# A change to a kernel

A Trainium2 kernel in Tile. Each change is traced through the code before it is run; then its result is given, and at the end why.

## The inputs

From the reference program:

~~~python
D_MODEL = 1024
BATCH = 1
SEQ = 256
DEPTH = 2
N_EVEN = (DEPTH + 1) // 2
N_ODD = DEPTH // 2
D_FF = 2816
N_MOD = 9
EPS = 1e-6
ATT_HEADS = 4
ATT_QK_DIM = 64
ATT_V_DIM = 2 * ATT_QK_DIM
QK_COLS = ATT_HEADS * 2 * ATT_QK_DIM
ATT_WIDTH = ATT_HEADS * ATT_V_DIM
Q_BLOCK = 128
POOL_WINDOWS = (2, 4, 8, 16)
POOL_GROUPS = len(POOL_WINDOWS)
POOL_WIDTH = D_MODEL // 2
POOL_GROUP_DIM = POOL_WIDTH // POOL_GROUPS
AB_IN_WIDTH = 2 * QK_COLS + ATT_WIDTH + POOL_WIDTH
MIX_WIDTH = ATT_WIDTH + POOL_WIDTH
CONV_WIDTH = D_MODEL
CONV_K = 3
DEPTH_2 = 1
ROPE_THETA = 500000.0
NORM_EPS = 1e-6
MLA_HEADS = 8
MLA_NOPE = 64
MLA_ROPE = 32
MLA_V = 64
KV_LORA = 4 * MLA_V
Q_LORA = 3 * KV_LORA
ATTN_Q_BLOCK = 128
MOBA_HEADS = 8
MOBA_HD = 64
MOBA_ROT = MOBA_HD // 4
MOBA_BLOCK = 256
MOBA_TOPK = 3
MOBA_Q_CHUNK = 32
N_GROUPS = 4
EXPERTS_PER_GROUP = 8
N_EXPERTS = N_GROUPS * EXPERTS_PER_GROUP
EXPERT_TOPK = 2
EXPERT_FF = 256
EXPERT_BLOCK = 256
IN_WIDTH = sum(IN_SPLITS)
def setup_inputs(seed=0):
    out = dict(first_inputs(seed))
    for name, value in second_inputs(seed + 1).items():
        if name != "x":
            out[name + "_2"] = value
    return out
def setup_inputs(seed=0):
    import zlib
    import numpy as np
    out = dict(_drawn_inputs(seed))
    spreads = {}
    factors = {'qk_norm_g': 3.026,
     'lambda_q1': 8.0,
     'attn_norm_2': 8.0,
     'q_norm_2': 8.0,
     'kv_norm_2': 8.0,
     'ffn_norm_2': 4.344,
     'b_router_group_2': 7.728,
     'b_router_expert_2': 8.0,
     'final_norm_2': 2.805}
    for name, (base, spread) in spreads.items():
        noise = np.random.default_rng([zlib.crc32(name.encode()), seed]).standard_normal(out[name].shape)
        drawn = base * np.exp(spread * noise) if base else spread * noise
        out[name] = jnp.asarray(drawn.astype(out[name].dtype))
    for name, factor in factors.items():
        out[name] = (out[name] * factor).astype(out[name].dtype)
    return out
~~~

## The kernel

This version passes the check below. Parts that the changes do not touch are left out, as marked.

~~~python
import itertools
from contextlib import ExitStack
import concourse.bass as bass
import concourse.tile as tile
from concourse import mybir
F32 = mybir.dt.float32
F32R = mybir.dt.float32r
BF16 = mybir.dt.bfloat16
I32 = mybir.dt.int32
AF = mybir.ActivationFunctionType
ALU = mybir.AluOpType
AX = mybir.AxisListType
PSUM = bass.MemoryType.PSUM
P = 128
D = 1024
T = 256
NF = 11
EPS = 1e-6
NRAW = 2
NW = 2
CAP = 32
NEG = -1.0e30
BIG = 64.0
VEC = {}
# ... lines 25 to 28 left out
    VEC[_n] = (_o, _w)
    _o += _w
NVEC = _o
CST = {}
# ... lines 33 to 36 left out
NCST = _o
class K:
    def __init__(self, tc, A, out, dbg=None):
        self.tc, self.nc, self.A, self.out, self.dbg = tc, tc.nc, A, out, dbg or {}
        self.last_dma = self.mark = None
        self.ring = self.wring = self.acc_rest = None
        self.cut = 1024
        self.turns, self.turn = {}, 0
        self.pre = []
    def debug(self, name, t):
        if name in self.dbg:
            self.nc.sync.dma_start(self.dbg[name], t)
    def build(self):
        with ExitStack() as ctx:
            tc = self.tc
            e = ctx.enter_context
            self.cp = e(tc.tile_pool(name="cp", bufs=1))
            self.raw = e(tc.tile_pool(name="raw", bufs=NRAW))
            self.wp = e(tc.tile_pool(name="wp", bufs=NW))
            self.rp = e(tc.tile_pool(name="rp", bufs=1))
            self.m8p = e(tc.tile_pool(name="m8p", bufs=2))
            self.tp = e(tc.tile_pool(name="tp", bufs=8))
            self.sp = e(tc.tile_pool(name="sp", bufs=3))
            self.pacc = e(tc.tile_pool(name="pacc", bufs=2, space=PSUM))
            self.pgu = e(tc.tile_pool(name="pgu", bufs=3, space=PSUM))
            self.pmi = e(tc.tile_pool(name="pmi", bufs=1, space=PSUM))
            self.body()
    def t1(self, dt=F32):
        return self.tp.tile([P, T], dt, tag="t1", name="t1", bufs=8)
    def t2(self, dt=F32):
        return self.tp.tile([P, 2 * T], dt, tag="t2", name="t2", bufs=4)
    def pp(self, dt=F32):
        return self.tp.tile([P, D], dt, tag="pp", name="pp", bufs=2)
    def m8(self, dt=F32, tag="m8"):
        t = self.m8p.tile([P, 8, T], dt, tag=tag, name="m8")
        return t[:, 0:4, :], t[:, 4:8, :]
    def gap_begin(self, a, b):
        nc = self.nc
        xa = self.rp.tile([P, 2, 8, T + 2], F32R, tag="xa", name="xa")
        aH, aL = xa[:, 0], xa[:, 1]
        nc.scalar.copy(aH[:, :, T:T + 1], b.unsqueeze(2))
        nc.vector.tensor_tensor(aH[:, :, T + 1:T + 2], b.unsqueeze(2), aH[:, :, T:T + 1].bitcast(F32), op=ALU.subtract)
        return {"a": a, "b": b, "aH": aH, "aL": aL}
    def gap_chunk(self, n, k):
        nc = self.nc
        g = n["a"][:, k:k + 1]
        nc.scalar.activation(n["aH"][:, k, :T], self.xT[:, k, :], AF.Copy, scale=g)
        nc.vector.scalar_tensor_tensor(n["aL"][:, k, :T], self.xT[:, k, :], g, n["aH"][:, k, :T].bitcast(F32),
                                       op0=ALU.mult, op1=ALU.subtract)
    def gap_pair(self, src0, src1, n, parts=1):
        if "rb" not in n:
            steps = self.gap_rows(n)
            return self.pair(src0, src1, n["aH"], n["aL"], T + 2, lambda k: k in (0, 3, 5, 7) and next(steps, None))
        if "h" not in n:
            n["h"], n["todo"] = self.h_tiles(), iter(range(8))
        def chunk(k):
            k = next(n["todo"]) if k % parts == 0 else None
            if k is not None:
                self.h_chunk(k, n["h"], n["rb"], n["a"], n["b"], True)
        return self.pair(src0, src1, n["aH"], n["aL"], T + 2, chunk, False)
    def gap_rows(self, n):
        yield
        ev = self.stat_rows(n["stat"])
        yield
        r = self.rsqrt(self.stat_cols(*ev)[:, :2], D)
        yield
        ps = self.bcast(r)
        n["rb"] = self.tp.tile([P, T], F32, tag="rb", name="rb", bufs=1)
        self.nc.scalar.copy(n["rb"], ps[:, :T])
        yield
# ... lines 107 to 119 left out
    def gap_fin(self, n, ps):
        nc = self.nc
        col = self.small(1, tag="gc")
        nc.vector.tensor_reduce(col, ps[:, T:T + 2], AX.X, ALU.add)
        t = self.t1()
        nc.vector.tensor_tensor(t, ps[:, :T], n["rb"], op=ALU.mult)
        return t, col
    def a4(self, dt=F32):
        return self.tp.tile([P, 4, T], dt, tag="a4", name="a4", bufs=2)
    def small(self, w, dt=F32, tag="s"):
        return self.sp.tile([P, w], dt, tag=f"{tag}{w}", name=f"sm{w}")
    def acc2(self):
        self.acc_rest = None
        return self.pacc.tile([P, 2, 512], F32, tag="acc", name="acc")
    def acc(self):
        if self.acc_rest is not None:
            t, self.acc_rest = self.acc_rest, None
            return t
        t = self.acc2()
        self.acc_rest = t[:, 1]
        return t[:, 0]
    def gu(self):
        return self.pgu.tile([P, 512], F32, tag="gu", name="gu")
    def mi(self):
        return self.pmi.tile([P, 512], F32, tag="mi", name="mi")
    def set_ring(self, raw, wsp):
        self.ring, self.wring = raw, wsp
    def oldest(self, kinds):
        seen, best = {}, None
        for k in kinds:
            q = k if isinstance(k, str) else k[0]
            n = seen[q] = seen.get(q, -1) + 1
            t = self.turns.get((q, n), -1)
            if best is None or t < best[0]:
                best = t, (q, n), k
        self.turns[best[1]] = self.turn = self.turn + 1
        return best[2]
    def slot(self):
        kind = self.oldest(self.ring)
        return self.tile8(kind, "raw") if isinstance(kind, str) else kind[1]
    def tile8(self, kind, name):
        pool = {"raw": self.raw, "m8": self.m8p, "m8b": self.m8p, "wh": self.wp, "wl": self.wp, "u": self.tp}.get(kind, self.rp)
        return pool.tile([P, 2048], F32, tag=kind, name=name, **({"bufs": 1} if kind == "u" else {}))
    def load(self, src, n=2048):
        r = self.slot()
        src = src if isinstance(src, list) else [src]
        m = n // len(src)
        for i, s in enumerate(src):
            d = r[:, i * m:i * m + m]
            self.dma(d if len(s.shape) == 2 else d.rearrange("p (f d) -> p f d", f=s.shape[1]), s)
        return r
    def dma(self, dst, src):
        d = self.nc.sync.dma_start(dst, src)
        self.after(d, self.last_dma)
        self.last_dma = d
    def after(self, b, a):
        if a is not None:
            self.tc.add_manual_dep(b.ins, a.ins.name, mybir.DependencyInfo(
                mybir.DependencyClass.NoSync, mybir.DependencyReason.DATA), reason="order")
    def two(self, kind, dt, name):
        return self.rp.tile([P, 2, 8 * (T + 2) if kind == "xa" else 2048], dt, tag=kind, name=name)
    def both(self, kind, name):
        return self.two(kind, F32R, name).rearrange("p z (k t) -> p z k t", k=8)
    def split(self, src, nk, n):
        r = self.load(src, nk * n)
        kind = self.oldest(self.wring)
        if kind != "w":
            t = self.two(kind, F32R, "wx")
            wh, wl = t[:, 0, :2048], t[:, 1, :2048]
        else:
            wh = self.wp.tile([P, 2048], F32R, tag="wh", name="wh")
            wl = self.wp.tile([P, 2048], F32R, tag="wl", name="wl")
        w = nk * n
        for lo in range(0, w, self.cut):
            c = slice(lo, min(lo + self.cut, w))
            self.nc.scalar.copy(wh[:, c], r[:, c])
            self.nc.vector.tensor_tensor(wl[:, c], r[:, c], wh[:, c].bitcast(F32), op=ALU.subtract)
        v = lambda t: t[:, :w].rearrange("p (k n) -> p k n", k=nk)
        return v(wh), v(wl)
    def mm3(self, out, wh, wl, xh, xl, start, stop):
        mm = self.nc.tensor.matmul
        mm(out, wh, xh, start=start, stop=False, skip_group_check=True)
        mm(out, wh, xl, start=False, stop=False, skip_group_check=True)
        mm(out, wl, xh, start=False, stop=stop, skip_group_check=True)
    def mm2(self, out, wh, wl, x2, start, stop):
        mm = self.nc.tensor.matmul
        mm(out.rearrange("p (z t) -> p z t", z=2), wh, x2, start=start, stop=False, skip_group_check=True)
        mm(out[:, :T], wl, x2[:, 0], start=False, stop=stop, skip_group_check=True)
    def v(self, name, i=0, n=None):
        o, w = VEC[name]
        return self.vec[:, o + i:o + i + (w - i if n is None else n)]
    def k(self, name, i=0, n=None):
        o, w = CST[name]
        return self.cst[:, o + i:o + i + (w - i if n is None else n)]
    def mod_col(self, l, i):
        return self.sp.tile([P, 8], F32, tag=f"mod{i}", name="col", bufs=2)
    def bias(self, l, i):
        o = VEC["b_ada"][0] + (l * 9 + i) * 8
        return self.vec[:, o:o + 8]
    def rows_to_col(self, ps, l, i):
        ev = self.t1()
        self.nc.vector.tensor_copy(ev, ps[:, :T])
        return self.ev_to_col(ev, l, i)
    def ev_to_col(self, ev, l, i):
        nc = self.nc
        pt = self.gu()
        for h in range(2):
            nc.tensor.transpose(pt[:, h * P:h * P + P], ev[:, h * P:h * P + P], self.ident)
        col = self.mod_col(l, i)
        src = pt[:, :T].rearrange("p (h j z) -> p h j z", h=2, j=4)[:, :, :, 0]
        nc.vector.tensor_tensor(col.rearrange("p (j h) -> p h j", h=2), src, self.bias(l, i).rearrange("p (j h) -> p h j", h=2), op=ALU.add)
        return col
    def gemv_mm(self, l, i, ps):
        nc = self.nc
        for t in range(4):
            g = self.load(self.A["w_ada"][l * 9 + i - 2, t]).rearrange("p (k n) -> p k n", k=2)
            for kk in range(2):
                k = 2 * t + kk
                for j in range(4):
                    nc.tensor.matmul(ps[32 * j:32 * j + 32, :T], self.cpad[:, k, :], g[:, kk, T * j:T * j + T],
                                     start=(k == 0), stop=(k == 7), skip_group_check=True,
                                     tile_position=(0, 32 * j))
            yield
    def gemv_pieces(self, l, i, res):
        ps = self.gu()
        yield from self.gemv_mm(l, i, ps)
        res[(l, i)] = self.rows_to_col(ps, l, i)
    def gemv_steps(self, l, i, res):
        nc = self.nc
        acc = self.tile8("u", "gacc")[:, :D]
        for t in range(4):
            g = self.load(self.A["w_ada"][l * 9 + i - 2, t]).rearrange("p (k n) -> p k n", k=2)
            for kk in range(2):
                k = 2 * t + kk
                c = self.cpad[:, k, 0:1]
                if k == 0:
                    d = nc.vector.tensor_scalar(acc, g[:, kk, :], c, None, op0=ALU.mult)
                else:
                    d = nc.vector.scalar_tensor_tensor(acc, g[:, kk, :], c, acc, op0=ALU.mult, op1=ALU.add)
                self.after(d, self.mark)
            if t == 3:
                ps = self.gu()
                for j in range(4):
                    nc.tensor.matmul(ps[32 * j:32 * j + 32, :T], self.ones[:, :32], acc[:, T * j:T * j + T],
                                     start=True, stop=True, skip_group_check=True, tile_position=(0, 32 * j))
                ev = self.tp.tile([P, T], F32, tag="gev", name="gev", bufs=1)
                nc.vector.tensor_copy(ev, ps[:, :T])
                yield
                res[(l, i)] = self.ev_to_col(ev, l, i)
            else:
                yield
# ... lines 271 to 288 left out
    def scale_col(self, l, n, col):
        a = self.sp.tile([P, 8], F32, tag="acol", name="acol", bufs=4)
        self.nc.vector.scalar_tensor_tensor(a, col, 1.0, self.v("norm_g", (l * 3 + n) * 8, 8), op0=ALU.add, op1=ALU.mult)
        return a
    def sq_add(self, src, stat):
        if len(stat) == 3:
            self.sq_sum(stat, 0, 2)
        s = self.tp.tile([P, 512], F32, tag="sq", name="sq", bufs=3)
        self.nc.scalar.activation(s, src, AF.Square)
        stat.append(s)
    def sq_sum(self, stat, lo, hi):
        if lo == 0:
            self.st = self.mi()
        for n in range(lo, hi):
            j = n % 4
            self.nc.tensor.matmul(self.st[32 * j:32 * j + 32, :T], self.ones[:, :32], stat[n // 2][:, (n % 2) * T:(n % 2) * T + T],
                                  start=(n < 4), stop=True, skip_group_check=True, tile_position=(0, 32 * j))
    def stat_rows(self, stat):
        n = 2 * len(stat)
        self.sq_sum(stat, 2 if n > 6 else 0, n)
        rows = 32 * min(n, 4)
        ev = self.t1()
        self.nc.vector.tensor_copy(ev[:rows], self.st[:rows, :T])
        return ev, rows
    def stat_cols(self, ev, rows):
        cs = self.mi()
        for tt in range(2):
            self.nc.tensor.matmul(cs[:, tt:tt + 1], ev[:rows, tt * P:tt * P + P], self.k("first")[:rows],
                                  start=(tt == 0), stop=True, skip_group_check=True)
        return cs
    def col_sum(self, stat):
        return self.stat_cols(*self.stat_rows(stat))
    def rsqrt(self, st, n, w=2):
        nc = self.nc
        ms = self.small(w)
        nc.vector.tensor_scalar(ms, st, 1.0 / n, EPS, op0=ALU.mult, op1=ALU.add)
        r = self.small(w, tag="r")
        self.pow = nc.gpsimd.tensor_tensor(r, ms, self.mhalf[:, :w], op=ALU.pow)
        return r
    def bcast(self, rcol, ps=None):
        ps = self.mi() if ps is None else ps
        for tt in range(2):
            self.nc.tensor.transpose(ps[:, tt * P:tt * P + P], rcol[:, tt:tt + 1].to_broadcast([P, P]), self.ident)
        return ps
    def h_tiles(self):
        self.h2 = self.both("h", "h")
        return self.h2[:, 0], self.h2[:, 1]
    def rstd_rows(self, stat):
        return self.bcast(self.rsqrt(self.col_sum(stat)[:, :2], D))
    def h_chunk(self, k, h, rb, a, b, pool=False):
        nc = self.nc
        hH, hL = h
        t, f = self.t1(), self.t1()
        (nc.gpsimd if pool else nc.vector).tensor_tensor(t, self.xT[:, k, :], rb[:, :T], op=ALU.mult)
        if k % 2 == 0:
            nc.scalar.activation(hH[:, k, :], t, AF.Identity, bias=b[:, k:k + 1], scale=a[:, k:k + 1])
            nc.vector.tensor_scalar(f, t, a[:, k:k + 1], b[:, k:k + 1], op0=ALU.mult, op1=ALU.add)
        else:
            nc.scalar.activation(f, t, AF.Identity, bias=b[:, k:k + 1], scale=a[:, k:k + 1])
            nc.scalar.copy(hH[:, k, :], f)
        nc.vector.tensor_tensor(hL[:, k, :], f, hH[:, k, :].bitcast(F32), op=ALU.subtract)
    def split_act(self, src, oH, oL):
        nc = self.nc
        nc.scalar.copy(oH, src)
        return nc.vector.tensor_tensor(oL, src, oH.bitcast(F32), op=ALU.subtract)
    def add_res(self, d, srcs, g, stat, nxt=None):
        nc = self.nc
        for j in range(2):
            x = self.xT[:, 2 * d + j, :]
            if g is None:
                nc.vector.tensor_tensor(x, srcs[j], x, op=ALU.add)
            else:
                nc.vector.scalar_tensor_tensor(x, srcs[j], g[:, 2 * d + j:2 * d + j + 1], x, op0=ALU.mult, op1=ALU.add)
        self.sq_add(self.xT[:, 2 * d:2 * d + 2, :].rearrange("p a b -> p (a b)"), stat)
        if nxt is not None:
            for j in range(2):
                self.gap_chunk(nxt, 2 * d + j)
    def ffn(self, l, j, n, steps, count, done, ready=None):
        nc = self.nc
        points = iter([1] * 9 + [1, 0] * 3 + [0, 1] * 3 if count > 1 else [1, 0] * 7)
        parts = []
        ring = self.ring[:NRAW + 1]
        def advance():
            for _ in range(next(points, 0)):
                next(steps, None)
        for p in range(NF):
# ... lines 375 to 384 left out
            if gap or p == 0:
                if gap:
                    pss = self.gap_pair(g, u, n, 2)
                else:
                    pss = self.pair(g, u, *n["h"], T, lambda k: [ready(i) for i in {0: (0, 1, 2), 2: (3,)}.get(k, ())])
                    self.set_ring(ring, self.wring)
                for f in range(2):
                    s = self.t1()
                    if gap:
                        tg, cg = self.gap_fin(n, pss[f])
                        nc.scalar.activation(s, tg, AF.Silu, bias=cg[:, 0:1])
                        tu, cu = self.gap_fin(n, pss[2 + f])
                        nc.vector.scalar_tensor_tensor(a2[:, f], tu, cu[:, 0:1], s, op0=ALU.add, op1=ALU.mult)
                    else:
                        nc.scalar.activation(s, pss[f][:, :T], AF.Silu)
                        nc.vector.tensor_tensor(a2[:, f], s, pss[2 + f][:, :T], op=ALU.mult)
            else:
                first = p == (1 if ready else 3)
                if first:
                    xa = self.two("xa", F32, "raw")
                    self.turns[("xa0", 0)] = self.turns[("xa1", 0)] = self.turn
                    self.set_ring(ring + [("xa0", xa[:, 0, :2048]), ("xa1", xa[:, 1, :2048])], self.wring)
                if p >= 2:
                    self.cut = 2048
                w = self.split(g, 8, T), self.split(u, 8, T)
                for f in range(2):
                    ps = self.acc2()
                    c = slice(f * P, f * P + P)
                    for z, (wh, wl) in enumerate(w):
                        for k in range(8):
                            self.mm2(ps[:, z], wh[:, k, c], wl[:, k, c], self.h2[:, :, k, :], start=(k == 0), stop=(k == 7))
                    y = self.t2().rearrange("p (z t) -> p z t", z=2)
                    nc.scalar.copy(y, ps[:, :, T:])
                    nc.vector.tensor_tensor(y, y, ps[:, :, :T], op=ALU.add)
# ... lines 419 to 424 left out
                advance()
        stat, nxt, late = [], None, []
        pairs = [(p, min(p + 2, NF)) for p in range(0, NF, 2)]
        def residual(k, ps):
            x = self.xT[:, k, :]
            for z in range(2):
                nc.vector.scalar_tensor_tensor(x, ps[:, z * T:z * T + T], hg[:, k:k + 1], x, op0=ALU.mult, op1=ALU.add)
        def after(k):
            if nxt is not None:
                self.gap_chunk(nxt, k)
            if k % 2:
                self.sq_add(self.xT[:, k - 1:k + 1, :].rearrange("p a b -> p (a b)"), stat)
        for h in range(2):
            accs = [self.acc() if h == 0 or d > 1 else self.gu() for d in range(4)]
            todo = pairs if h == 0 else pairs[:3] + pairs[-1:] + pairs[3:-1]
            for i, (lo, hi) in enumerate(todo):
                m = 2 * (hi - lo)
                src = [self.A["ffn_wd"][l, j, p].rearrange("k (f d) -> k f d", f=2)[:, :, 512 * h:512 * h + 512] for p in range(lo, hi)]
                wh, wl = self.split(src, m, 512)
                for d in range(4):
                    c = slice(d * P, d * P + P)
                    for q in range(m):
                        self.mm2(accs[d], wh[:, q, c], wl[:, q, c], parts[lo + q // 2][:, q % 2],
                                 start=(i == q == 0), stop=(i == len(todo) - 1 and q == m - 1))
                    if late:
                        residual(*late.pop(0))
                if h == 1 and 0 < i < 5:
                    after(i - 1)
                advance()
            if h == 0:
                gate, nxt = done()
                self.set_ring(ring, self.wring)
                hg = self.sp.tile([P, 8], F32, tag="hg", name="hg", bufs=2)
                nc.vector.tensor_scalar(hg, gate, 0.5, None, op0=ALU.mult)
                residual(0, accs[0])
                residual(1, accs[1])
                late += [(2, accs[2]), (3, accs[3])]
            else:
                for _ in steps:
                    pass
                for d in range(4):
                    residual(4 + d, accs[d])
                    after(4 + d)
        self.cut = 1024
        if nxt is None:
            return {"stat": stat}
        nxt["stat"] = stat
        return nxt
    def proj_pieces(self, src, nk, cols, xH, xL, evac):
        wh, wl = self.split(src, nk, cols)
        ps = self.gu()
        for f in range(cols // P):
            for k in range(nk):
                self.mm3(ps[:, f * T:f * T + T], wh[:, k, f * P:f * P + P], wl[:, k, f * P:f * P + P],
                         xH[:, k, :], xL[:, k, :], start=(k == 0 and f == 0), stop=(k == nk - 1))
            if f == cols // P - 1:
                evac(ps)
            yield
    def proj(self, src, nk, cols, xH, xL):
        got = []
        for _ in self.proj_pieces(src, nk, cols, xH, xL, got.append):
            pass
        return got[0]
    def tok_pieces(self, src, nk, cols, xH, xL, evac):
        wh, wl = self.split(src, nk, cols)
        ps = self.gu()
        for tt in range(2):
            c = slice(tt * P, tt * P + P)
            for k in range(nk):
                self.mm3(ps[:, tt * cols:tt * cols + cols], xH[:, k, c], xL[:, k, c], wh[:, k, :], wl[:, k, :],
                         start=(k == 0 and tt == 0), stop=(k == nk - 1))
            if tt == 1:
                evac(ps)
            yield
    def proj_tok(self, src, nk, cols, xH, xL):
        got = []
        for _ in self.tok_pieces(src, nk, cols, xH, xL, got.append):
            pass
        return got[0]
    def outproj(self, name, nk, x, g, order=None, nxt=None, then=None):
        order = list(range(nk)) if order is None else order
        self.set_ring(self.ring, ["w"])
        stat = []
        for d in range(4):
# ... lines 509 to 525 left out
    def mixer0(self, n, filler, steps, res):
# ... lines 527 to 537 left out
        def stats(q):
            st = self.mi()
            for tt in range(2):
                for hd in range(4):
                    o = tt * 8 + hd * 2
                    nc.tensor.matmul(st[:, o:o + 2], q[:, hd, tt * P:tt * P + P], self.k("blk"),
                                     start=True, stop=True, skip_group_check=True)
            return self.rsqrt(st[:, 0:16], 64, 16)
        pss = self.gap_pair(A["w_in_ab"][2], A["w_in_ab"][3], n)
        self.set_ring(self.ring, ["w", "w", "xa"])
        hH, hL = n["h"]
        for i in range(4):
            t, c = self.gap_fin(n, pss[i])
# ... lines 551 to 555 left out
        def u_evac(i):
            def f(ps):
                nc.scalar.copy(uT[:, 2 * i:2 * i + 2, 16:], ps.rearrange("p (a b) -> p a b", a=2))
            return f
# ... lines 560 to 564 left out
        def v_evac(i):
            def f(ps):
                nc.scalar.copy(vt.rearrange("p (t a) b -> p t (a b)", t=2)[:, :, i * T:i * T + T],
                               ps.rearrange("p (t b) -> p t b", t=2))
            return f
# ... lines 570 to 595 left out
        def pool(g):
            cur = uT[:, g, :]
            for i in range(g + 1):
                s = 1 << i
                nx = self.t2()[:, :272]
                nc.gpsimd.memset(nx[:, 0:16], 0.0)
                nc.vector.tensor_tensor(nx[:, 16:], cur[:, 16:], cur[:, 16 - s:272 - s], op=ALU.add)
                cur = nx
            nc.vector.tensor_tensor(cur[:, 16:32], cur[:, 16:32], self.k("corr", g * 16, 16), op=ALU.mult)
            nc.vector.scalar_tensor_tensor(dT[:, g, :], cur[:, 16:], 1.0 / (2 << g), uT[:, g, 16:], op0=ALU.mult, op1=ALU.subtract)
        def pool_mm(g):
            ps = self.gu()
            nc.tensor.matmul(ps[:, :T], pw[:, g * P:g * P + P], dT[:, g, :], start=True, stop=True)
            sc = self.v("pool_scale", g, 1)
            nc.scalar.activation(mixH[:, 4 + g, :], ps[:, :T], AF.Copy, scale=sc)
            nc.vector.scalar_tensor_tensor(mixL[:, 4 + g, :], ps[:, :T], sc, mixH[:, 4 + g, :].bitcast(F32),
                                           op0=ALU.mult, op1=ALU.subtract)
        def pools(*gs):
            for g in gs:
                pool(g)
                pool_mm(g)
                yield
# ... lines 618 to 668 left out
        def chain(*gs):
            for g in gs:
                yield from g
        def ahead():
            self.set_ring(self.ring, ["w"])
            self.pre.append(self.split(A["w_out_ab"][0], 8, T))
            yield
# ... lines 676 to 683 left out
    def pipeline(heads, fill, n=1):
        live, todo = [], list(heads)
        while live or todo:
            if todo:
                live.append(todo.pop(0))
            live = [h for h in live if next(h, "end") != "end"]
            for _ in range(n):
                next(fill, None)
    def mixer1(self, n, steps):
        nc, A = self.nc, self.A
        o = VEC["conv_w"][0]
        for d in range(4):
# ... lines 696 to 718 left out
            for a in range(2):
                k = 2 * d + a
                w = [self.vec[:, o + j * 8 + k:o + j * 8 + k + 1] for j in range(3)]
                y = self.t1()
                nc.scalar.activation(y, vp[:, a, 0:T], AF.Copy, scale=w[0])
                nc.vector.scalar_tensor_tensor(y, vp[:, a, 1:T + 1], w[1], y, op0=ALU.mult, op1=ALU.add)
                nc.vector.scalar_tensor_tensor(y, vp[:, a, 2:T + 2], w[2], y, op0=ALU.mult, op1=ALU.add)
                ys.append(y)
            if d == 0:
                ps1 = self.gap_pair(A["w_in_c"][0], A["w_in_c"][5], n)
                hH, hL = n["h"]
                self.set_ring(self.ring, ["w", "w", "xa"])
                mix = self.both("mix", "mix")
                mixH, mixL = mix[:, 0], mix[:, 1]
# ... lines 733 to 735 left out
            else:
                pb = self.proj(A["w_in_c"][d], 8, T, hH, hL)
            for a in range(2):
                if d > 0:
# ... lines 740 to 745 left out
    def scores(self, sc, qs, ks):
        nc = self.nc
        for tt in range(2):
            n, o = P * (tt + 1), P * tt
            for z in range(2):
                nc.tensor.matmul(sc[z][:, o:o + n], qs[z][:, tt * P:tt * P + P], ks[z][:, :n],
                                 start=(tt == 0), stop=False, skip_group_check=True)
        for z in range(2):
            for tt in range(2):
                o = P * tt + P * tt
                nc.tensor.matmul(sc[z][:, o:o + P], self.identb, self.maskb, start=False, stop=True, skip_group_check=True)
    def attend(self, c, qs, ks, scol, sconst, vt, out):
# ... lines 758 to 768 left out
        else:
            v = lambda t: t.rearrange("p (z t) -> p z t", z=2)
            nc.vector.scalar_tensor_tensor(v(nm), v(mx), -1.0, scol.unsqueeze(1).to_broadcast([P, 2, 2]), op0=ALU.mult, op1=ALU.mult)
        sm = self.small(4, tag="sum")
        pb = self.pp()
        ri = self.small(4, tag="ri")
        for z in range(2):
            p = pb[:, 384 * z:384 * z + 384]
            for tt in range(2):
                i = 2 * z + tt
                nc.scalar.activation(p[:, part[tt]], sc[z][:, part[tt]], AF.Exp, bias=nm[:, i:i + 1],
                                     scale=sconst if scol is None else scol[:, tt:tt + 1], accum_out=sm[:, i:i + 1])
        for z in range(2):
            p = pb[:, 384 * z:384 * z + 384]
# ... lines 783 to 792 left out
            w = self.t2()
            nc.scalar.copy(w[:, :384], wt[:, :384])
            ws.append(w)
        yield
        po = self.mi()
        for i, (cols, r) in enumerate(((slice(0, T), slice(0, T)), (slice(P, T), slice(T, T + P)))):
            for z in range(2):
                hd = 2 * c + z
                nc.tensor.matmul(po[64 * z:64 * z + 64, cols], vt[:, i, hd * 64:hd * 64 + 64], ws[z][:, r],
                                 start=(i == 0), stop=(i == 1), skip_group_check=True)
        nc.scalar.copy(out[:, c, :], po[:, :T])
        yield
    def block2(self, stat):
        nc, A = self.nc, self.A
        hH, hL = self.h_tiles()
        o = VEC["attn_norm"][0]
        for k in range(8):
            g = self.vec[:, o + k:o + k + 1]
            nc.scalar.activation(hH[:, k, :], self.xT[:, k, :], AF.Copy, scale=g)
            nc.vector.scalar_tensor_tensor(hL[:, k, :], self.xT[:, k, :], g, hH[:, k, :].bitcast(F32), op0=ALU.mult, op1=ALU.subtract)
        rope = self.slot()
        self.dma(rope[:, :1024], A["rope"])
        rt = self.a4()
        nc.gpsimd.tensor_copy(rt[:, 0:2, :].rearrange("p a b -> p (a b)"), rope[:, 0:512])
        rcol = self.rsqrt(self.col_sum(stat)[:, :2], D)
        pb = self.bcast(rcol)
        rb = self.tp.tile([P, T], F32, tag="rb", name="rb", bufs=1)
        nc.vector.tensor_copy(rb, pb[:, :T])
        for i in range(2):
            nc.vector.tensor_tensor(rt[:, 2 + i, :], rope[:, 512 + i * T:768 + i * T], rb, op=ALU.mult)
        cq = self.both("mix", "cq")
        cqH, cqL = cq[:, 0], cq[:, 1]
        def comp(i, norm, H, L, sq):
            ps = self.proj(A["w_in"][i], 8, T, hH, hL)
            for a in range(2):
                g = self.v(norm[0], norm[1] + a, 1)
                nc.scalar.activation(H[:, a, :], ps[:, a * T:a * T + T], AF.Copy, scale=g)
                nc.vector.scalar_tensor_tensor(L[:, a, :], ps[:, a * T:a * T + T], g, H[:, a, :].bitcast(F32), op0=ALU.mult, op1=ALU.subtract)
            self.sq_add(ps, sq)
        def comb(sq, n):
            st = self.col_sum(sq)
            ms = self.small(2)
            r2 = self.small(2, tag="r2")
            nc.vector.tensor_tensor(r2, rcol, rcol, op=ALU.mult)
            nc.vector.scalar_tensor_tensor(ms, st[:, :2], 1.0 / n, r2, op0=ALU.mult, op1=ALU.mult)
            nc.vector.tensor_scalar(ms, ms, EPS, None, op0=ALU.add)
            r = self.small(2, tag="r")
            nc.gpsimd.tensor_tensor(r, ms, self.mhalf[:, :2], op=ALU.pow)
            c = self.sp.tile([P, 2], F32, tag=f"comb{n}", name="comb", bufs=1)
            nc.vector.tensor_tensor(c, r, rcol, op=ALU.mult)
            return c
# ... lines 844 to 846 left out
        def moba(i):
            dst = qb if i < 2 else kb
            ps = self.proj(A["w_in"][4 + i], 8, T, hH, hL)
            x = self.t2()
            nc.scalar.copy(x, ps)
            for a in range(2):
                xa = x[:, a * T:a * T + T]
                s = self.t1()
                nc.vector.stream_shuffle(s, xa, m8)
                nc.gpsimd.tensor_tensor(xa, xa, rt[:, 2, :], op=ALU.mult)
                nc.vector.tensor_tensor(s, s, rt[:, 3, :], op=ALU.mult)
                nc.vector.tensor_tensor(dst[:, 2 * (i % 2) + a, :], xa, s, op=ALU.add)
        sq = []
        self.moe_slots()
# ... lines 861 to 871 left out
        wh, wl = self.split(A["w_in_kr"], 8, 32)
        ps = self.gu()
        for k in range(8):
            self.mm3(ps[0:32, :T], wh[:, k, :], wl[:, k, :], hH[:, k, :], hL[:, k, :], start=(k == 0), stop=(k == 7))
        x = self.t1()
        nc.vector.tensor_tensor(x[0:32], ps[0:32, :T], rb[0:32], op=ALU.mult)
# ... lines 878 to 881 left out
        krope = self.tp.tile([P, T], F32, tag="krope", name="krope", bufs=1)
        nc.gpsimd.tensor_tensor(krope[0:32], x[0:32], s[0:32], op=ALU.add)
        for i in range(2):
            ps = self.proj_tok(A["w_in"][8 + i], 8, T, hH, hL)
            for tt in range(2):
                nc.scalar.activation(vb[:, 2 * tt + i, :], ps[:, tt * T:tt * T + T], AF.Copy, scale=rcol[:, tt:tt + 1])
        self.moe_fetch(2)
        pk = self.bcast(combkv)
        rk = self.tp.tile([P, T], F32, tag="rk", name="rk", bufs=1)
# ... lines 891 to 934 left out
        def gate_evac(z, i, j):
            def f(pg):
                if z == 1 and j == 0:
                    gt.append(self.m8())
                nc.vector.tensor_tensor(gt[i][z][:, 2 * j:2 * j + 2, :], pg.rearrange("p (a b) -> p a b", a=2),
                                        rb.unsqueeze(1).to_broadcast([P, 2, T]), op=ALU.mult)
            return f
# ... lines 942 to 956 left out
        def parts(o):
            p = []
            for c in range(2):
                hi, lo = self.t2(F32R), self.t2(F32R)
                self.split_act(pair(o, 2 * c), hi, lo)
                p += [(hi[:, :T], lo[:, :T]), (hi[:, T:], lo[:, T:])]
            return p
# ... lines 964 to 1008 left out
    def keep_warm(self, n):
        ps = self.gu()
        for _ in range(n):
            self.nc.tensor.matmul(ps, self.identb, self.warm, start=True, stop=True)
    def first_index(self, val, mx, tmp, iota):
        nc = self.nc
        eq, c, oh = (tmp[:, i] for i in range(3))
        s = list(val.shape)
        nc.vector.tensor_tensor(eq, val, mx.to_broadcast(s), op=ALU.is_equal)
        nc.vector.scalar_tensor_tensor(c, eq, -BIG, iota, op0=ALU.mult, op1=ALU.add)
        ix = self.sp.tile(s[:2] + [1], F32, tag=f"ix{s[1]}", name="ix", bufs=2)
        nc.vector.tensor_reduce(ix, c, AX.X, ALU.min)
        nc.vector.tensor_tensor(oh, c, ix.to_broadcast(s), op=ALU.is_equal)
        return oh
    def moe_slots(self):
        self.kinds = (["u", "rawx", ("xa", 1), ("mix", 0), ("mix", 1)] + ["m8b"] * 2 + [("xa", 0), ("h", 0), ("h", 1)]
                      + ["raw"] * NRAW + ["wh", "wl"] * NW + ["m8"] * 2 + ["xT"])
        self.exq, self.exn = {}, 0
        self.ext = {"xa": self.two("xa", F32, "o")}
    def ex_tile(self, kind, name):
        if isinstance(kind, str):
            return self.tile8(kind, name)
        kind, z = kind
        if kind not in self.ext:
            self.ext[kind] = self.two(kind, F32, name)
        return self.ext[kind][:, z, :2048]
    def moe_begin(self):
        nc, A = self.nc, self.A
        self.wr = self.tp.tile([P, 8, 36], F32, tag="wr", name="wr", bufs=1)
        self.dma(self.wr.rearrange("p a b -> p (a b)"), A["w_router"])
        self.lg = None
        self.io1 = self.sp.tile([P, 32], F32, tag="io1", name="io1", bufs=1)
        nc.vector.tensor_scalar(self.io1, self.k("iota"), 1.0, None, op0=ALU.add)
    def moe_fetch(self, upto):
        A = self.A
        for n in range(self.exn, min(upto, 96)):
            g, i = divmod(n, 12)
            src = (A["w_exp_gate"][g, i] if i < 4 else A["w_exp_up"][g, i - 4] if i < 8
                   else A["w_exp_down"][g, (i - 8) % 2, (i - 8) // 2])
            t = self.ex_tile(self.kinds[n % len(self.kinds)], "ex")
            self.dma(t, src)
            self.exq[(g, i)] = t
            self.exn = n + 1
# ... lines 1052 to 1070 left out
    def moe(self, stat):
# ... lines 1072 to 1075 left out
        lgs = self.sp.tile([P, 72], F32, tag="lgs", name="lgs", bufs=1)
# ... lines 1077 to 1079 left out
        G = self.sp.tile([P, 2, 4], F32, tag="G", name="G", bufs=1)
        tmp = self.tp.tile([P, 8, 8, 8], F32, tag="sq", name="tmp", bufs=3)
# ... lines 1082 to 1086 left out
        st = lambda w, tag, b=1: self.sp.tile([P, 2, w], F32, tag=tag, name=tag, bufs=b)
# ... lines 1088 to 1090 left out
        goh = self.first_index(G, gm, self.sp.tile([P, 3, 2, 4], F32, tag="gt3", name="gt3", bufs=1), io[:, 0:4].unsqueeze(1).to_broadcast([P, 2, 4]))
# ... lines 1092 to 1097 left out
        s8 = lambda w, tag, dt=F32: self.sp.tile([P, 8, w], dt, tag=tag, name=tag, bufs=1)
# ... lines 1099 to 1119 left out
        rank, cnt = self.sp.tile([P, 8, 8], F32, tag="rank", name="rank", bufs=1), self.small(32, tag="cnt")
# ... lines 1121 to 1140 left out
        Wt, W = flat(W), self.sp.tile([P, 8, 8], F32, tag="Wg", name="Wg", bufs=1)
# ... lines 1142 to 1148 left out
        def prep(g):
            R = self.t2()
            R, SR = R[:, :T], R[:, T:]
            SW = self.t1()
# ... lines 1153 to 1160 left out
            def gather(*ks):
                ps = self.gu()
                for i, k in enumerate(ks):
                    for tt in range(2):
                        nc.tensor.matmul(ps[:, i * P:i * P + P], xtok[tt][:, k * P:k * P + P], SR[:, tt * P:tt * P + P],
                                         start=(tt == 0), stop=(tt == 1), skip_group_check=True)
                for i, k in enumerate(ks):
                    nc.scalar.activation(xg[:, k * P:k * P + P], ps[:, i * P:i * P + P], AF.Copy, scale=self.vec[:, ng + k:ng + k + 1])
            def weights():
                pt = self.mi()
                for tt in range(2):
                    nc.tensor.transpose(pt[:, tt * P:tt * P + P], SW[:, tt * P:tt * P + P], self.ident)
                swt = self.t1()
                nc.vector.tensor_copy(swt, pt[:, :T])
                return swt
            return xg, gather, weights
        nxt = prep(0)
        for g in range(8):
# ... lines 1179 to 1227 left out
            Y = [self.t2(), self.t2()]
# ... lines 1229 to 1234 left out
        ss = self.sp.tile([P, 2, 2], F32, tag="fs", name="ss", bufs=1)
# ... lines 1236 to 1243 left out
        for tt in range(2):
# ... lines 1245 to 1247 left out
            for h in range(2):
                z = zs[:, tt, h]
                if h == 0:
                    nc.scalar.activation(z, z, AF.Copy, scale=r)
                else:
                    nc.vector.tensor_scalar(z, z, r, None, op0=ALU.mult)
                nc.sync.dma_start(self.out[tt * P:tt * P + P, 512 * h:512 * h + 512], z)
    def overflow(self, mxi, rank, W, rcol, xtok, hn, w):
        nc, tc, A = self.nc, self.tc, self.A
        n = nc.values_load(mxi[0:1, 0:1], min_val=0, max_val=T, skip_runtime_bounds_check_because="a count of tokens")
        with tc.If(n > CAP):
            wov = self.sp.tile([P, 8, 8], F32, tag="wov", name="wov", bufs=1)
# ... lines 1260 to 1263 left out
            hn = hn.rearrange("p (a b) -> p a b", a=8)
            o = VEC["ffn_norm"][0]
            for k in range(8):
                px = self.gu()
                for tt in range(2):
                    nc.tensor.transpose(px[:, tt * P:tt * P + P], xtok[tt][:, k * P:k * P + P], self.ident)
                nc.vector.scalar_tensor_tensor(hn[:, k, :], px[:, :T], self.vec[:, o + k:o + k + 1], rb,
                                               op0=ALU.mult, op1=ALU.mult)
            w8 = w.rearrange("p (a b) -> p a b", a=8)
# ... lines 1273 to 1297 left out
    def body(self):
        nc, A = self.nc, self.A
        self.vec = self.cp.tile([P, NVEC], F32, name="vec")
        self.cst = self.cp.tile([P, NCST], F32, name="cst")
        nc.sync.dma_start(self.vec, A["vecs"])
        nc.sync.dma_start(self.cst, A["cst"])
        self.xT = self.rp.tile([P, 8, T], F32, tag="xT", name="xT")
        nc.sync.dma_start(self.xT.rearrange("p a b -> p (a b)"), A["x"])
        self.ident = self.k("ident")
        self.ones = self.cp.tile([P, P], F32, name="ones")
        nc.vector.memset(self.ones, 1.0)
        self.mhalf = self.cp.tile([P, 32], F32, name="mhalf")
        nc.vector.memset(self.mhalf, -0.5)
        bt = self.cp.tile([P, 4, P], BF16, name="bt")
# ... lines 1312 to 1315 left out
        self.cpad = self.cp.tile([P, 8, 32], F32, name="cpad")
        nc.vector.memset(self.cpad, 0.0)
        nc.scalar.activation(self.cpad[:, :, 0], self.v("c"), AF.Silu)
        raws = ["raw"] * NRAW + ["rawx"]
        ffn_ring = (raws + ["m8", "m8", "m8b", "m8b"], ["w", "w", "mix"])
        self.set_ring(*ffn_ring)
        stat = []
        for d in range(4):
            self.sq_add(self.xT[:, 2 * d:2 * d + 2, :].rearrange("p a b -> p (a b)"), stat)
        m = {(0, 0): self.mod_col(0, 0), (0, 1): self.mod_col(0, 1)}
        a0 = self.sp.tile([P, 8], F32, tag="acol", name="acol", bufs=4)
        rb = self.rstd_rows(stat)
        h = self.h_tiles()
        def ready(q):
            for i in (1, 0):
                self.first_cols(i, q, m[(0, i)])
            c = slice(2 * q, 2 * q + 2)
            nc.vector.scalar_tensor_tensor(a0[:, c], m[(0, 1)][:, c], 1.0, self.v("norm_g", 2 * q, 2), op0=ALU.add, op1=ALU.mult)
            for k in (2 * q, 2 * q + 1):
                self.h_chunk(k, h, rb, a0, m[(0, 0)])
        def steps(*ids):
            for i in ids:
                yield from self.gemv_steps(*i, m)
        plan = [[(0, 2), (0, 3), (0, 4), (0, 5)], [], [(0, 8), (1, 0), (1, 1), (1, 2)],
                [(1, 3), (1, 4), (1, 5), (1, 6)], [], [(1, 8)]]
        begin = lambda l, i: self.gap_begin(self.scale_col(l, i, m[(l, 3 * i + 1)]), m[(l, 3 * i)])
        def made(g, keys):
            while not all(k in m for k in keys):
                next(g, None)
            return m[keys[0]]
        n = {"h": h}
        for l in range(2):
            g = steps(*plan[3 * l])
            n = self.ffn(l, 0, n, g, len(plan[3 * l]), lambda: (made(g, [(l, 2), (l, 3), (l, 4)]), begin(l, 1)), ready if l == 0 else None)
            self.debug(f"x{l}a", self.xT)
            if l == 0:
                mh, ml = self.mixer0(n, [(0, 7)], self.gemv_pieces(0, 6, m), m)
            else:
                mh, ml = self.mixer1(n, self.gemv_pieces(1, 7, m))
            n = begin(l, 2)
            n["stat"] = self.outproj("w_out_c" if l else "w_out_ab", 8, lambda k: (mh[:, k, :], ml[:, k, :]), m[(l, 5)],
                                     None if l else [4, 5, 6, 7, 0, 1, 2, 3], n)
            self.debug(f"x{l}b", self.xT)
            self.set_ring(raws, ffn_ring[1])
            g = steps(*plan[3 * l + 2])
            n = self.ffn(l, 1, n, g, len(plan[3 * l + 2]),
                         lambda: (made(g, [(l, 8)] + [(1, 0), (1, 1)] * (1 - l)), None if l else begin(1, 0)))
            self.debug(f"x{l}c", self.xT)
        stat = n["stat"]
        self.set_ring(["raw"] * NRAW, ["w"])
        stat = self.block2(stat)
        self.debug("x2", self.xT)
        self.moe(stat)
def _layout(i):
    import numpy as np
    f = np.float32
    def kp(w):
        w = np.asarray(w)
        s = w.shape
        return np.swapaxes(w.reshape(s[:-2] + (s[-2] // P, P, s[-1])), -3, -2)
    def grans(w, n):
        w = kp(w)
        k = w.shape[1]
        return w.reshape(P, k, -1, n).transpose(2, 0, 1, 3).reshape(-1, P, k * n)
    def cols(v):
        v = np.asarray(v)
        return v.reshape(-1, P).T
# ... lines 1383 to 1416 left out
    o["w_exp_down"] = w.transpose(0, 2, 4, 3, 1, 5).reshape(8, 2, 2, P, 2048)
    vec = np.zeros((P, NVEC), f)
    def put(n, a):
        b, w = VEC[n]
        vec[:a.shape[0], b:b + w] = a
    put("c", cols(i["c"]))
    put("norm_g", cols(i["norm_g"]))
# ... lines 1424 to 1429 left out
    put("conv_w", cols(i["conv_w"]))
    put("attn_norm", cols(i["attn_norm_2"]))
    put("q_norm", cols(i["q_norm_2"]))
    put("kv_norm", cols(i["kv_norm_2"]))
# ... lines 1434 to 1436 left out
    put("br", np.broadcast_to(br, (P, 36)))
    o["vecs"] = vec
    cst = np.zeros((P, NCST), f)
    def putc(n, a):
        b, w = CST[n]
        cst[:, b:b + w] = a
# ... lines 1443 to 1452 left out
    def tables(rot):
        half = rot // 2
        inv = np.power(f(500000.0), -np.arange(half, dtype=f) / f(half)).astype(f)
        ang = np.arange(T, dtype=f)[:, None] * inv[None, :]
        return np.cos(ang).astype(f).T, np.sin(ang).astype(f).T
    c, s = tables(32)
    C1, S1 = np.tile(np.concatenate([c, c]), (4, 1)), np.tile(np.concatenate([-s, s]), (4, 1))
    c, s = tables(16)
    C2 = np.tile(np.concatenate([c, c, np.ones((48, T), f)]), (2, 1))
    S2 = np.tile(np.concatenate([-s, s, np.zeros((48, T), f)]), (2, 1))
    o["rope"] = np.concatenate([C1, S1, C2, S2], 1)
    return {k: np.ascontiguousarray(a) for k, a in o.items()}
def kernel(**inputs):
# ... lines 1466 to 1471 left out
    for name, a in _layout(inputs).items():
        arrays[f"in_{name}_dram"] = a
        A[name] = nc.dram_tensor(f"in_{name}_dram", a.shape, _mybir.dt.from_np(a.dtype), kind="ExternalInput").ap()
    out = nc.dram_tensor("out_0_dram", (T, D), F32, kind="ExternalOutput").ap()
# ... lines 1476 to 1480 left out
~~~

## The check

Each version is built for the chip and then run in the instruction-level simulator with its race detector on. The run must end, and the outputs must be finite and agree with the reference within bounds. A version can fail by a data race, a semaphore race, a deadlock, NaN or inf, wrong values, a read of memory that it has not written, or a refusal by the build. The simulator fills memory that was never written with NaN and refuses most reads of bytes that still belong to an earlier tile. Tile gives a tile its slot at its first write; tiles of one tag take their slots in the order in which the code first writes them, while other ready work may be reordered; a deadlock over slots is found when the kernel is built.

## Change 1, to the kernel above

~~~diff
--- before.py
+++ after.py
@@ -144,6 +144,10 @@
         return self.pmi.tile([P, 512], F32, tag="mi", name="mi")
     def set_ring(self, raw, wsp):
         self.ring, self.wring = raw, wsp
+    def spare(self, kind):
+        t = self.two(kind, F32, "raw")
+        self.turns[(kind + "0", 0)] = self.turns[(kind + "1", 0)] = self.turn
+        return [(kind + str(z), t[:, z, :2048]) for z in range(2)]
     def oldest(self, kinds):
         seen, best = {}, None
         for k in kinds:
@@ -401,9 +405,7 @@
             else:
                 first = p == (1 if ready else 3)
                 if first:
-                    xa = self.two("xa", F32, "raw")
-                    self.turns[("xa0", 0)] = self.turns[("xa1", 0)] = self.turn
-                    self.set_ring(ring + [("xa0", xa[:, 0, :2048]), ("xa1", xa[:, 1, :2048])], self.wring)
+                    self.set_ring(ring + self.spare("xa"), self.wring)
                 if p >= 2:
                     self.cut = 2048
                 w = self.split(g, 8, T), self.split(u, 8, T)
@@ -434,6 +436,10 @@
                 self.gap_chunk(nxt, k)
             if k % 2:
                 self.sq_add(self.xT[:, k - 1:k + 1, :].rearrange("p a b -> p (a b)"), stat)
+        if l == j == 1:
+            self.set_ring(ring, self.wring)
+        else:
+            self.set_ring(ring + self.spare("h"), self.wring)
         for h in range(2):
             accs = [self.acc() if h == 0 or d > 1 else self.gu() for d in range(4)]
             todo = pairs if h == 0 else pairs[:3] + pairs[-1:] + pairs[3:-1]
@@ -453,7 +459,6 @@
                 advance()
             if h == 0:
                 gate, nxt = done()
-                self.set_ring(ring, self.wring)
                 hg = self.sp.tile([P, 8], F32, tag="hg", name="hg", bufs=2)
                 nc.vector.tensor_scalar(hg, gate, 0.5, None, op0=ALU.mult)
                 residual(0, accs[0])
@@ -466,6 +471,7 @@
                     residual(4 + d, accs[d])
                     after(4 + d)
         self.cut = 1024
+        self.set_ring(ring, self.wring)
         if nxt is None:
             return {"stat": stat}
         nxt["stat"] = stat
@@ -802,14 +808,9 @@
                                  start=(i == 0), stop=(i == 1), skip_group_check=True)
         nc.scalar.copy(out[:, c, :], po[:, :T])
         yield
-    def block2(self, stat):
+    def block2(self, stat, h):
         nc, A = self.nc, self.A
-        hH, hL = self.h_tiles()
-        o = VEC["attn_norm"][0]
-        for k in range(8):
-            g = self.vec[:, o + k:o + k + 1]
-            nc.scalar.activation(hH[:, k, :], self.xT[:, k, :], AF.Copy, scale=g)
-            nc.vector.scalar_tensor_tensor(hL[:, k, :], self.xT[:, k, :], g, hH[:, k, :].bitcast(F32), op0=ALU.mult, op1=ALU.subtract)
+        hH, hL = h
         rope = self.slot()
         self.dma(rope[:, :1024], A["rope"])
         rt = self.a4()
@@ -1338,6 +1339,9 @@
                 yield from self.gemv_steps(*i, m)
         plan = [[(0, 2), (0, 3), (0, 4), (0, 5)], [], [(0, 8), (1, 0), (1, 1), (1, 2)],
                 [(1, 3), (1, 4), (1, 5), (1, 6)], [], [(1, 8)]]
+        def last():
+            aH, aL = self.h_tiles()
+            return {"a": self.v("attn_norm"), "aH": aH, "aL": aL}
         begin = lambda l, i: self.gap_begin(self.scale_col(l, i, m[(l, 3 * i + 1)]), m[(l, 3 * i)])
         def made(g, keys):
             while not all(k in m for k in keys):
@@ -1359,11 +1363,11 @@
             self.set_ring(raws, ffn_ring[1])
             g = steps(*plan[3 * l + 2])
             n = self.ffn(l, 1, n, g, len(plan[3 * l + 2]),
-                         lambda: (made(g, [(l, 8)] + [(1, 0), (1, 1)] * (1 - l)), None if l else begin(1, 0)))
+                         lambda: (made(g, [(l, 8)] + [(1, 0), (1, 1)] * (1 - l)), last() if l else begin(1, 0)))
             self.debug(f"x{l}c", self.xT)
         stat = n["stat"]
         self.set_ring(["raw"] * NRAW, ["w"])
-        stat = self.block2(stat)
+        stat = self.block2(stat, (n["aH"], n["aL"]))
         self.debug("x2", self.xT)
         self.moe(stat)
 def _layout(i):
~~~

### Trace

1. The hunks, in order.
   - `spare(kind)`: new helper. It makes one `two(kind, F32, "raw")` tile, `[P, 2, 2048]` for `h` or `[P, 2, 8*(T+2)]` for `xa`, stamps `turns` for `kind+"0"` and `kind+"1"`, and returns two (name, view) entries.
   - Gate/up loop: the three inline `xa` lines become `self.spare("xa")`.
   - Before the down loop: `set_ring(ring)` for l = j = 1, otherwise `set_ring(ring + self.spare("h"))`.
   - After `done()`: the old `set_ring(ring, self.wring)` goes; it returns after `self.cut = 1024`.
   - `block2` takes `h`; its `h_tiles()` and eight activation/subtract pairs go.
   - `body`: `last()` builds `{"a", "aH", "aL"}` on a new `h` tile. It is `nxt` of ffn(1,1), and `n["aH"], n["aL"]` go to `block2`.

2. Is `spare("xa")` the old code? The tile call and the stamp are the same, and the entries are `("xa0", t[:, 0, :2048])` and `("xa1", t[:, 1, :2048])`. An `xa` row is 8*258 = 2064 elements, so 2048 fits. For `h`, `two` gives 2048, so the slice is the whole half. `both("h", ...)` makes the same `[P, 2, 2048]` footprint, so the `h` tag in `rp` (one buffer) does not grow.

3. Does the spare `h` tile overwrite activations still in use? In the gate/up loop the reader is `self.mm2(..., self.h2[:, :, k, :], ...)`, whose last trip is p = 10. `spare("h")` stands after the loop. Its slot is taken at the first write, a DMA, and must wait for the release of the old `h` tile, which depends on all its accessors, the p = 10 matmuls included. The later down matmuls use `parts[...]` and not `self.h2`. `parts` are allocated in lines left out; they cannot lie in the single `h` buffer while p = 10 still reads `self.h2`.

4. Slots by hand, ffn(0,0), down half 0. `ring` is `self.ring[:3]` = raw, raw, rawx. `spare` stamps h0 and h1 with the present turn, so the three raws, with earlier turns, go first and the fourth load takes h0: the comparison `t < best[0]` is strict and h0 stands before h1. The fifth load takes h1, then the raws come round again. Each half has six down loads, plus four per `gemv_steps` id, so both views are rewritten several times. `slot()` returns `kind[1]`, the same view, and each rewrite is a write after tracked reads (`nc.scalar.copy(wh[:, c], r[:, c])` and the subtract), which Tile orders.

5. Can a short load leave unwritten bytes that are read? The last pair (10, 11) has m = 2, so `load` gets n = 1024 with one source and writes `r[:, 0:1024]`. `split` has w = 1024 and `cut` = 2048, so c is 0:1024. A full pair has m = 4, n = 2048 and two pieces of 1024, and c is 0:2048. `gemv_steps` loads 2048 and reads `[P, 2, 1024]`. All reads are covered by writes.

6. Can a consumer outlive the slot? In `gemv_steps` the vector instructions on `g` are emitted before the `yield`, so no generator holds a raw view across a load. The generator is exhausted by `for _ in steps: pass` before the restoring `set_ring`. Hence no later load can name the h0 or h1 view. Closed for the case where `plan` is empty as well.

7. Does dropping the old `set_ring` matter for `xa`? Formerly xa0/xa1 stayed in the ring until `done()`, where `gap_begin` makes a new `xa`. Now they leave at the start of the down phase, so the last `xa` raw access is emitted earlier than before and the new tile's wait is on older work only.

8. Could the `h` tag deadlock? DMAs are chained by `self.after(d, self.last_dma)`, so the h0 load stands behind earlier loads and waits for the p = 10 matmuls. Those need splits of loads earlier in the chain, and weight slots freed by earlier matmuls. Nothing emitted before that DMA waits for it. The next `h` tile comes from the second `gap_pair` call of the following mixer or ffn (`n["h"] = self.h_tiles()`); its first write waits for splits of the down loads, whose weight slots are freed by down matmuls emitted earlier. No edge points backwards. What `pair` does inside is left out, but it is unchanged and the tag order is old h, spare, new h.

9. ffn(1,1): no spare `h` is made, so the only `h` tile after the loop is the one from `last()`. The condition uses `l` and `j`; `j` still holds the argument, since `self.A["ffn_wd"][l, j, p]` below it uses it. `last()` replaces `self.h2`, but only inside `done()` at the end of half 0, after the last `self.h2` read. The tuple parses as `(made(...), last() if l else begin(1, 0))`, and `hg` takes the gate as before.

10. Is the normalised operand written fully, and from final `xT`? `gap_chunk(nxt, k)` writes `n["aH"][:, k, :T]`; `aH` is `[P, 8, 256]`, so :T is the row. `n["a"][:, k:k+1]` is column `o + k` of `attn_norm`, the column the removed code took; block2 formerly indexed k = 0..7 there and `put` fills eight columns of 1024/128. The instructions match the removed pair: Copy with scale g, then mult and subtract.
    Chunks: residual 0 and 1 come with `done()`; residual 2 and 3 are popped in half 1, i = 0, d = 0 and 1. `after(0)` runs at i = 1, `after(3)` at i = 4, and `after(4 + d)` follows `residual(4 + d, ...)`, where both z terms have been added. So k = 0..7 are each written once, after their last `xT` update in this ffn.

11. Does the missing `"b"` or the T..T+2 columns bite? Those are read by `gap_pair` and `gap_fin`, and the dictionary from `last()` only meets `gap_chunk`, `nxt["stat"] = stat` and `block2`. `return nxt` now replaces `{"stat": stat}`, and `n["stat"]` still exists.

12. Anything between the `h` writes and block2's reads that claims the `h` slot? After the ffn the ring is `["raw"] * NRAW`, and `rope = self.slot()` takes raw. `moe_slots` first makes `xa`; `("h", 0)` is the ninth entry after `("xa", 0)` in `kinds`, reached only by a later fetch, whose tile comes after this one in tag order and waits for its release, as it did when block2 made the tile itself.

13. Engine legality: the spare is an F32 SBUF tile written by DMA and read by ScalarE and VectorE. `last()` adds SBUF-only instructions, and every operand starts at partition 0, so the quadrant hazard the Trainium skill gives for two SBUF inputs does not arise. No PSUM tile moves.

14. Weighing. No fault was found on any traced path. The riskiest new access is the first down-weight DMA into the spare `h` tile, against the p = 10 reads of `self.h2`; it is closed by `spare("h")` standing after the gate/up loop, with the slot handed over only on release. The remaining risk lies in left-out lines of `ffn` and `pair`. The forecast is that the version passes with the same values as before.

Verdict before the run: it passes the check (chance of passing: 90 in 100).

### Result

The version passed the check. It also gave the right result on a Trainium2 chip.

## Why change 1 passed

A near version deadlocked:

~~~text
DeadlockException: Deadlock detected!
Tile h_2129 (needed by I-2151, InstActivation from kernel.py::348) is waiting for a slot of tag 'h' (without tag= or offset=, a tile's tag is its name) of pool 'rp' (bufs=1); all of that tag's slots are held by raw_1423.
Tile t1_2193 (needed by I-2195, InstTensorTensor from kernel.py::346) is waiting for a slot of tag 't1' (without tag= or offset=, a tile's tag is its name) of pool 'tp' (bufs=8); all of that tag's slots are held by t1_2148, t1_2149, t1_2158, t1_2166, t1_2167, t1_2176, t1_2184, t1_2185.
[cut]
~~~

From that version to this one:

~~~diff
--- before.py
+++ after.py
@@ -472,4 +472,5 @@
                     after(4 + d)
         self.cut = 1024
+        self.set_ring(ring, self.wring)
         if nxt is None:
             return {"stat": stat}
~~~

The weak place is the `h` tag, which has one buffer and which the spare weight tile and the next activations take in turn. Tile frees a slot only after every access to its tile, so no load may be traced through the `h0`/`h1` views once the next `h` tile is to be written, if that load or its readers wait for work on the new `h`. The `self.set_ring(ring, self.wring)` after `self.cut = 1024` ensures this: it stands after the down loop and after `for _ in steps: pass`, so the views leave the ring with the ffn.

The near version lacks just that line. The mixers call `self.set_ring(self.ring, ...)`, which keeps the views, so loads of the following phase still go into the spare. Its message fits this: `h_2129`, first written by an activation (in `h_chunk`), waits for the one slot held by `raw_1423`, the spare. The spare cannot be released before its later loads are read; likely their weight slots wait for matmuls on the new `h`, which closes the cycle. The `t1` shortage likely follows, since `h_chunk` makes two `t1` tiles per call. Which phase and which load close the cycle is not printed; the first mixer is likely. The message gives the slot wait; the code gives the stale ring entries.

The trace in hindsight. Step 6 decided it: "no later load can name the h0 or h1 view", resting on the restoring `set_ring`, which is the very line the near version lacks. Step 8 then had the `h` order right: old `h`, spare, new `h`.

One count is false. Step 4 says "Each half has six down loads, plus four per `gemv_steps` id". Six per half is right, but the four loads per id are for the whole ffn: four ids give 16 loads in all, not 16 in each half. The verdict did not depend on it.

Steps 3 and 8 rested partly on left-out lines of `ffn` and `pair`; the pass settles the slot order there for the simulator, and the chip result was right too.

To carry over. When a load ring is lent views of a tile whose tag has one buffer, check that every such view leaves the ring before the next tile of that tag is written, including through code that re-sets the ring from its present value.
